# A change to a kernel

A Trainium2 kernel in raw Bass. Each change is traced through the code before it is run; then its result is given, and at the end why.

## The inputs

From the reference program:

~~~python
D_MODEL = 2048
BATCH = 1
SEQ = 512
DEPTH = 1
CHUNK = 64
HEAD_DIM = 64
EPS = 1e-6
MASK_VALUE = -1e30
A_Q_HEADS = 16
A_KV_HEADS = 4
A_GROUP = A_Q_HEADS // A_KV_HEADS
A_WINDOW = 128
A_WINDOW_CHUNKS = A_WINDOW // CHUNK
ROPE_THETA = 500000.0
ROT_DIM = HEAD_DIM // 4
B_HEADS = 16
B_LEFT_CHUNKS = 8
B_BAND = (B_LEFT_CHUNKS + 1) * CHUNK
REL_MIN = -(CHUNK - 1)
REL_MAX = 256
N_REL = REL_MAX - REL_MIN + 1
A_Q_W = A_Q_HEADS * HEAD_DIM
A_KV_W = A_KV_HEADS * HEAD_DIM
B_W = B_HEADS * HEAD_DIM
IN_W = A_Q_W + 2 * A_KV_W + 3 * B_W + 2 * D_MODEL
PEER_HEADS = 8
PEER_KEYS = 128
PEER_EXPERTS = PEER_KEYS * PEER_KEYS
PEER_QDIM = 256
PEER_HALF = PEER_QDIM // 2
PEER_TOPK = 16
TOKEN_BLOCK = 128
kernel_name = "hybrid_swa_sink_chunkrel_peer"
_drawn_inputs = setup_inputs
def setup_inputs(seed: int = 0) -> dict:
    key = jax.random.key(seed)
    ks = jax.random.split(key, 20)
    f32 = jnp.float32
    nrm = lambda k, shape, sc: jax.random.normal(k, shape, f32) * sc
    L = DEPTH
    return {
        'x': nrm(ks[0], (BATCH, SEQ, D_MODEL), 1.0),
        'norm1_gain': 1.0 + nrm(ks[1], (L, D_MODEL), 0.02),
        'w_in': nrm(ks[2], (L, D_MODEL, IN_W), D_MODEL ** -0.5),
        'b_gate': nrm(ks[3], (L, 2 * D_MODEL), 0.02),
        'q_norm_a': 1.0 + nrm(ks[4], (L, HEAD_DIM), 0.02),
        'k_norm_a': 1.0 + nrm(ks[5], (L, HEAD_DIM), 0.02),
        'attn_sinks': nrm(ks[6], (L, A_Q_HEADS), 0.5),
        'q_norm_b': 1.0 + nrm(ks[7], (L, HEAD_DIM), 0.02),
        'k_norm_b': 1.0 + nrm(ks[8], (L, HEAD_DIM), 0.02),
        'rel_bias': nrm(ks[9], (L, B_HEADS, N_REL), 0.1),
        'w_branch_a': nrm(ks[10], (L, A_Q_W, D_MODEL), A_Q_W ** -0.5),
        'w_branch_b': nrm(ks[11], (L, B_W, D_MODEL), B_W ** -0.5),
        'w_out': nrm(ks[12], (L, D_MODEL, D_MODEL), D_MODEL ** -0.5),
        'norm2_gain': 1.0 + nrm(ks[13], (L, D_MODEL), 0.02),
        'peer_w_query': nrm(ks[14], (L, D_MODEL, PEER_HEADS * PEER_QDIM), D_MODEL ** -0.5),
        'peer_sub_keys1': nrm(ks[15], (L, PEER_HEADS, PEER_KEYS, PEER_HALF), PEER_HALF ** -0.5),
        'peer_sub_keys2': nrm(ks[16], (L, PEER_HEADS, PEER_KEYS, PEER_HALF), PEER_HALF ** -0.5),
        'peer_down': nrm(ks[17], (L, PEER_EXPERTS, D_MODEL), D_MODEL ** -0.5),
        'peer_up': nrm(ks[18], (L, PEER_EXPERTS, D_MODEL), PEER_HEADS ** -0.5),
    }
def setup_inputs(seed=0):
    import zlib
    import numpy as np
    out = dict(_drawn_inputs(seed))
    spreads = {}
    factors = {'norm1_gain': 4.901,
     'b_gate': 8.0,
     'q_norm_a': 8.0,
     'k_norm_a': 7.778,
     'attn_sinks': 8.0,
     'q_norm_b': 8.0,
     'k_norm_b': 8.0,
     'rel_bias': 3.658,
     'norm2_gain': 8.0}
    for name, (base, spread) in spreads.items():
        noise = np.random.default_rng([zlib.crc32(name.encode()), seed]).standard_normal(out[name].shape)
        drawn = base * np.exp(spread * noise) if base else spread * noise
        out[name] = __import__('jax').numpy.asarray(drawn.astype(out[name].dtype))
    for name, factor in factors.items():
        out[name] = (out[name] * factor).astype(out[name].dtype)
    return out
~~~

## The kernel

This version passes the check below. Parts that the changes do not touch are left out, as marked.

~~~python
import numpy as np
import concourse.bass as bass
from concourse import mybir
from contextlib import ExitStack
D = 2048
S = 512
P = 128
CT = D // P
TT = S // P
HD = 64
EPS = 1e-6
A_PAIRS = 8
B_PAIRS = 8
A_QW, A_KVW, B_W = 1024, 256, 1024
N_GATE = 2 * CT
HEADS = 8
TOPK = 16
KEYS = 128
EXPERT_TILES = 128
GROUPS = EXPERT_TILES // 4
B_PRE = 0
B_ATT_A = 5
B_ATT_B = B_ATT_A + 4 * 7
B_EPI = B_ATT_B + 4 * 8
B_BRANCH = B_EPI + 3
B_OUT = B_BRANCH + 16
B_QUERY = B_OUT + 16
B_DOWN = B_QUERY + 16
B_UP = B_DOWN + EXPERT_TILES
N_BLOCKS = B_UP + 4 * GROUPS
DOWN_TOPK = 11
GATE_GROUPS = 16
GT = S // GATE_GROUPS
MAIN, AUX, SC, TR, YB = 0, 2, 3, 5, 7
F32, F32R, U32 = mybir.dt.float32, mybir.dt.float32r, mybir.dt.uint32
ACT = mybir.ActivationFunctionType
ALU = mybir.AluOpType
AX = mybir.AxisListType.X
C_G1, C_G2, C_BG, C_QA, C_KA, C_QB, C_KB, C_SINK, C_EPS, N_COLS = 0, 16, 32, 64, 65, 66, 67, 68, 84, 85
def need(eng, sem, value):
    if not (isinstance(value, int) and value <= 0):
        eng.wait_ge(sem, value)
def repeat(eng, n, body, first=0):
    body(first)
    if n - first == 2:
        body(first + 1)
    elif n - first > 2:
        with eng.Fori(first + 1, n) as i:
            body(i)
def build(nc, x_t, w_stream, small, keys_t, rel_ext, consts, out):
    ctx = ExitStack()
    with ctx:
        sem = lambda name: ctx.enter_context(nc.semaphore(name))
        K = 1024
        BASE = 16512
        def at(name, kb, cols, dt=F32):
            return nc.alloc_sbuf_tensor_at(name, [P, cols], dt, offset=BASE + int(kb * K))
        raw = [at(f"w_raw{s}", 8 * s, 2048) for s in range(2)]
        whi = [at(f"w_hi{s}", 16 + 8 * s, 2048, F32R) for s in range(2)]
        wlo = [at(f"w_lo{s}", 32 + 8 * s, 2048, F32R) for s in range(2)]
        cst = at("cst", 48, 6 * 128)
        ident, head_ones, rot_t, ones = (cst[:, 128 * k:128 * k + 128] for k in range(4))
        mask_a = at("mask_a", 51, 256)
        iota = at("iota", 52, 128)
        cols = at("cols", 52.5, N_COLS)
        qscaled = at("qscaled", 52.875, 2)
        xn_hi, xn_lo = at("xn_hi", 53, CT * S, F32R), at("xn_lo", 85, CT * S, F32R)
        y_hi, y_lo = at("y_hi", 53, CT * S, F32R), at("y_lo", 85, CT * S, F32R)
        h = at("h", 53, CT * S)
        s_all = at("s_all", 85, TT * 16 * KEYS)
        gate_buf = at("gate_buf", 85, KEYS * GT)
        oh2 = [at(f"oh2_{s}", 101 + 2 * s, 512, F32R) for s in range(2)]
        oh1 = at("oh1", 105, 512)
        g_oh = [at(f"g_oh_{s}", 107 + 4 * s, 1024, F32R) for s in range(2)]
        g_part = [at(f"g_part{s}", kb, 512) for s, kb in enumerate((115, 205))]
        act_hi = [at(f"act_hi{s}", 85 + 8 * s, 4 * S, F32R) for s in range(2)]
        act_lo = [at(f"act_lo{s}", 101 + 8 * s, 4 * S, F32R) for s in range(2)]
        x_raw = at("x_raw", 117, CT * S)
        y_all = at("y_all", 117, CT * S)
        mix_hi, mix_lo = at("mix_hi", 117, CT * S, F32R), at("mix_lo", 149, CT * S, F32R)
        hn_hi, hn_lo = at("hn_hi", 117, CT * S, F32R), at("hn_lo", 149, CT * S, F32R)
        q_st, k_st, q_at, k_at = (at(n, 149 + 2 * k, S) for k, n in enumerate(["q_st", "k_st", "q_at", "k_at"]))
        v_raw, v_st, v_at = (at(n, 157 + 2 * k, S) for k, n in enumerate(["v_raw", "v_st", "v_at"]))
        g_raw = [at(f"g_raw{s}", 163 + 2 * s, S) for s in range(3)]
# ... lines 85 to 88 left out
        bias = [at(f"bias{s}", 189 + 2 * s, S) for s in range(2)]
# ... lines 90 to 96 left out
        m1 = [at(f"m1_{s}", 197 + 2 * s, S) for s in range(2)]
        m2 = [at(f"m2_{s}", 201 + 2 * s, S) for s in range(2)]
        ss2, sq2, diag = (at(n, 181 + 2 * k, S) for k, n in enumerate(["ss2", "sq2", "diag"]))
        mean2, root2, newt2 = (at(n, 187 + k / 32, TT) for k, n in enumerate(["mean2", "root2", "newt2"]))
        keys = at("keys", 191, 16 * KEYS)
        q_sb = [at(f"q_sb{s}", 199 + 2 * s, S) for s in range(2)]
        hn_t = [at(f"hn_t{s}", 199 + 2 * s, S) for s in range(4)]
        gel_all = at("gel_all", 181, 4 * S)
        gel = [gel_all[:, S * s:S * (s + 1)] for s in range(4)]
        tk_in, tk_m, cand, cand_m, eq, prod = (
# ... lines 107 to 117 left out
        ps = ctx.enter_context(nc.psum_tensor("ps", [P, 8, 512], F32))
        bias_skew = nc.dram_tensor("bias_skew", [16, P * 640], F32).ap()
        gate_dram = nc.dram_tensor("gate_dram", [N_GATE, P, S], F32).ap()
        gel_dram = nc.dram_tensor("gel_dram", [GROUPS, P, 4 * S], F32).ap()
        g_dram = nc.dram_tensor("g_dram", [GATE_GROUPS, P, KEYS * GT], F32).ap()
# ... lines 123 to 127 left out
        hi_ready, lo_ready = sem("w_hi_ready"), sem("w_lo_ready")
        quarters = sem("mm_quarters")
        sq_acc, xsq, ss_mm = sem("sq_summed"), sem("x_squared"), sem("sum_over_features")
        x_log, x_guess, eps_ready = sem("x_log"), sem("x_rstd_guess"), sem("x_eps_ready")
        xhi_ready, xlo_ready = sem("x_hi_ready"), sem("x_lo_ready")
        hlo_pool = sem("hn_lo_odd_tiles")
        mean_ready, v_scaled = sem("mean_square_ready"), sem("values_scaled")
        qs_ready = sem("gains_scaled")
        tile_out = sem("tile_out")
# ... lines 137 to 146 left out
        gb_ready, sig_ready, mix_done = sem("gate_biased"), sem("gate_sigmoid"), sem("mix_done")
        xh_in, h_done, ss2_done, ss2_mm, y02 = sem("x_again"), sem("h_done"), sem("h_squares"), sem("h_sum"), sem("h_root")
        diag_ready, rstd2_mm = sem("h_rstd_diagonal"), sem("h_rstd_spread")
        hs_ready, hhi_ready, hlo_ready = sem("h_scaled"), sem("hn_hi_ready"), sem("hn_lo_ready")
        keys_in, qsb_ready, ks_mm, sall = sem("keys_in"), sem("query_sb"), sem("key_scores_mm"), sem("key_scores")
        gel_done, gel_out = sem("gelu_done"), sem("gelu_stored")
        tv_sub, tv_exp, tk_done, tk_tr = sem("top_shifted"), sem("top_exp"), sem("topk_done"), sem("topk_transposed")
# ... lines 154 to 159 left out
        def raw_count(base, j, i, per=4):
            return 16 * ((base + j) // 2 + 1) + 8 * per * i
        def skewed(head):
            return bias_skew[head, 127:127 + P * 639].rearrange("(p c) -> p c", c=639)[:, 0:512]
        @block.sync
        def _(sp):
            def load_x(k):
                sp.dma_start(x_raw[:, 2048 * k:2048 * (k + 1)], x_t[:, 2048 * k:2048 * (k + 1)]).then_inc(s_x[k], 16)
            sp.dma_start(raw[0][:, :], w_stream[0]).then_inc(raw_in[0], 16)
            load_x(0)
            load_x(1)
            load_x(2)
            sp.dma_start(raw[1][:, :], w_stream[1]).then_inc(raw_in[1], 16)
            load_x(3)
            def load(i):
                for s in range(2):
                    need(sp, hi_ready, 2 * i + s - 1)
                    need(sp, lo_ready, 2 * i + s - 1)
                    src = w_stream[2 * i + s] if isinstance(i, int) else w_stream[bass.ds(2 * i + s, 1)].rearrange("a p c -> (a p) c")
                    sp.dma_start(raw[s][:, :], src).then_inc(raw_in[s], 16)
            repeat(sp, N_BLOCKS // 2, load, 1)
            for f in range(CT):
                sp.wait_ge(acc_done, CT * (GROUPS - 1) + f + 1)
                sp.dma_start(out[:, S * f:S * (f + 1)], h[:, S * f:S * (f + 1)]).then_inc(s_out, 16)
            sp.wait_ge(s_out, 16 * CT)
        @block.gpsimd
        def _(pool):
            def split(i):
                for s in range(1 if isinstance(i, int) and i == 0 else 0, 2):
                    pool.wait_ge(hi_ready, 2 * i + s + 1)
                    nc.gpsimd.tensor_tensor(wlo[s][:, :], raw[s][:, :], whi[s][:, :].bitcast(F32),
                                            ALU.subtract).then_inc(lo_ready, 1)
            def low_odd(ring, hi_, lo_, hi_done, done):
                for c in range(1, CT, 2):
                    pool.wait_ge(hi_done, c + 1)
                    nc.gpsimd.tensor_tensor(lo_[:, S * c:S * (c + 1)], ring[c % 4][:, :],
                                            hi_[:, S * c:S * (c + 1)].bitcast(F32), ALU.subtract).then_inc(done, 1)
            pool.wait_ge(lo_ready, 1)
            split(0)
            with pool.Fori(1, B_QUERY // 2 + 1) as i:
                split(i)
            low_odd(hn_t, hn_hi, hn_lo, hhi_ready, hlo_pool)
            with pool.Fori(B_QUERY // 2 + 1, N_BLOCKS // 2) as i:
                split(i)
        @block.scalar
        def _(act):
            def hi(base, j, i=0, per=4):
                s = (base + j) % 2
                b = base + j + per * i
                act.wait_ge(raw_in[s], raw_count(base, j, i, per))
                need(act, quarters, 4 * (b - 1))
                nc.scalar.activation(whi[s][:, :], raw[s][:, :], ACT.Copy).then_inc(hi_ready, 1)
            def take(b, s, dst):
                act.wait_ge(quarters, 4 * b + 4)
                nc.scalar.activation(dst, ps[:, MAIN + s, :], ACT.Copy).then_inc(tile_out, 1)
            def square(b, src):
                act.wait_ge(tile_out, b + 1)
                nc.scalar.activation(sq[:, :], src, ACT.Square).then_inc(sq_ready, 1)
            def rsqrt_guess(t):
                act.wait_ge(mean_ready, t + 1)
                nc.scalar.activation(rst[:, :], var[:, :], ACT.Ln)
                act.drain()
                nc.scalar.activation(rst[:, :], rst[:, :], ACT.Exp, scale=-0.5).then_inc(var_ready, 1)
            def take_v(t, dst):
                act.wait_ge(vt_ready, t + 1)
                nc.scalar.activation(dst, ps[:, AUX, :], ACT.Copy).then_inc(v_sb, 1)
            def take_gate(b, s, slot, gi, stored):
                need(act, g_out[slot], 16 * stored)
                take(b, s, g_raw[slot][:, :])
                act.wait_ge(tile_out, b + 1)
                dst = gate_dram[gi] if isinstance(gi, int) else gate_dram[bass.ds(gi, 1)].rearrange("a p c -> (a p) c")
                act.dma_start(dst, g_raw[slot][:, :]).then_inc(g_out[slot], 16)
            def keys_of(kind, s):
                return min(s % 4 + 1, 2 if kind == "A" else 4)
# ... lines 234 to 250 left out
            def load_bias(head, slot):
                act.dma_start(bias[slot][:, :], skewed(head)).then_inc(bias_in[slot], 16)
# ... lines 253 to 390 left out
            def branches(i):
                act.wait_ge(ylo_ready, CT)
                need(act, mix_done, 4 * i)
                for f in range(4):
                    act.dma_start(g_in[f][:, :].rearrange("p (g t) -> p g t", g=2),
                                  gate_dram[bass.ds(8 * i + 2 * f, 2)].rearrange("g p t -> p g t")).then_inc(gin[f], 16)
                for f in range(4):
                    hi(B_BRANCH, f + 2, i)
                    act.wait_ge(gb_ready, 4 * i + f + 1)
                    nc.scalar.activation(g_in[f][:, :], g_in[f][:, :], ACT.Sigmoid).then_inc(sig_ready, 1)
            repeat(act, 4, branches)
            act.wait_ge(quarters, 4 * B_OUT)
            act.dma_start(h[:, :], x_t).then_inc(xh_in, 16)
            act.wait_ge(mix_done, 16)
            act.dma_start(keys[:, :], keys_t).then_inc(keys_in, 16)
            def project_out(i):
                for f in range(4):
                    hi(B_OUT, f + 2, i)
            repeat(act, 4, project_out)
            nc.scalar.activation(newt2[:, 0:1], cols[:, C_EPS:C_EPS + 1], ACT.Sqrt)
            act.drain()
            act.wait_ge(ss2_mm, 1)
            nc.scalar.activation(root2[:, :], ps[:, AUX, 0:TT], ACT.Sqrt, bias=cols[:, C_EPS:C_EPS + 1],
                                 scale=1.0 / D).then_inc(y02, 1)
            for c in range(CT):
                act.wait_ge(hs_ready, c + 1)
                nc.scalar.activation(hn_hi[:, S * c:S * (c + 1)], hn_t[c % 4][:, :], ACT.Copy).then_inc(hhi_ready, 1)
            def queries(i):
                for f in range(4):
                    t = 4 * i + f
                    act.wait_ge(quarters, 4 * (B_QUERY + t) + 4)
                    need(act, ks_mm, t - 1)
                    nc.scalar.activation(q_sb[f % 2][:, :], ps[:, MAIN + f % 2, :], ACT.Copy).then_inc(qsb_ready, 1)
                    hi(B_QUERY, f + 2, i)
            repeat(act, 4, queries)
            def gelus(i, extra=None):
                for e in range(4):
                    t = 4 * i + e
                    if extra:
                        extra(2 * e)
                        extra(2 * e + 1)
                    act.wait_ge(quarters, 4 * (B_DOWN + t) + 4)
                    if e == 0:
                        need(act, gel_out, 16 * i)
                    nc.scalar.activation(gel[e], ps[:, MAIN + e % 2, :], ACT.Gelu).then_inc(gel_done, 1)
                    hi(B_DOWN, e + 2, i)
                act.wait_ge(gel_done, 4 * i + 4)
                dst = gel_dram[i] if isinstance(i, int) else gel_dram[bass.ds(i, 1)].rearrange("a p c -> (a p) c")
                act.dma_start(dst, gel_all[:, :]).then_inc(gel_out, 16)
            repeat(act, DOWN_TOPK - 2, gelus)
# ... lines 441 to 443 left out
            act.wait_ge(tk_tr, 1)
            nc.scalar.activation(gt_hi[:, :].bitcast(F32R), ps[:, TR, :], ACT.Copy).then_inc(gthi_ready, 1)
            gelus(DOWN_TOPK - 1)
            def store_gates(g):
                act.wait_ge(g_sb, 8 * g + 8)
                dst = g_dram[g] if isinstance(g, int) else g_dram[bass.ds(g, 1)].rearrange("a p c -> (a p) c")
                act.dma_start(dst, gate_buf[:, :]).then_inc(g_dma, 16)
            def gelus_and_gates(i):
                g = i - DOWN_TOPK
# ... lines 453 to 466 left out
            def load_group(g, s):
                dst = gel_dram[g] if isinstance(g, int) else gel_dram[bass.ds(g, 1)].rearrange("a p c -> (a p) c")
                act.dma_start(gel_in[s][:, :], dst).then_inc(up_in[s], 16)
                act.dma_start(g_exp[s][:, :].rearrange("p (g c) -> p g c", g=GATE_GROUPS),
                              g_view[:, :, bass.ds(g, 1), :].rearrange("p g k c -> p (g k) c")).then_inc(up_in[s], 16)
            def act_high(n, s, e):
                act.wait_ge(a_mul, n + 1)
                nc.scalar.activation(act_hi[s][:, S * e:S * (e + 1)], gel_in[s][:, S * e:S * (e + 1)],
                                     ACT.Copy).then_inc(a_hi, 1)
# ... lines 476 to 503 left out
        def _(v):
            vec = nc.vector
            def newton(var_, rst_, newt_):
                vec.tensor_tensor(newt_[:, :], rst_[:, :], rst_[:, :], ALU.mult)
                v.drain()
                vec.tensor_tensor(newt_[:, :], newt_[:, :], var_[:, :], ALU.mult)
                v.drain()
                vec.tensor_scalar(newt_[:, :], newt_[:, :], -0.5, 1.5, ALU.mult, ALU.add)
                v.drain()
            def normed(t, dst, gain):
                v.wait_ge(var_ready, t + 1)
                newton(var, rst, newt)
                vec.scalar_tensor_tensor(out=dst, in0=dst, scalar=gain, in1=rst[:, :], op0=ALU.mult, op1=ALU.mult)
                v.drain()
                vec.tensor_tensor(dst, dst, newt[:, :], ALU.mult).then_inc(nrm_done, 1)
            def rope(t, src, dst):
                v.wait_ge(rot_ready, t + 1)
                vec.tensor_tensor(rope_t[:, :], ps[:, AUX, :], sin[:, :], ALU.mult)
                vec.tensor_tensor(dst, src, cos[:, :], ALU.mult)
                v.drain()
                vec.tensor_tensor(dst, dst, rope_t[:, :], ALU.add).then_inc(rope_done, 1)
# ... lines 525 to 549 left out
            def first_rstd():
                v.wait_ge(x_guess, 1)
                vec.tensor_tensor(newt[:, :], eps_x[:, :], rstd_x[:, :], ALU.mult)
                v.drain()
                vec.scalar_tensor_tensor(out=newt[:, :], in0=newt[:, :], scalar=-0.5 / EPS, in1=rstd_x[:, :],
                                         op0=ALU.mult, op1=ALU.mult)
                v.drain()
                vec.scalar_tensor_tensor(out=rstd_x[:, :], in0=newt[:, :], scalar=1.5, in1=rstd_x[:, :],
                                         op0=ALU.add, op1=ALU.mult)
                v.drain()
            def mean_square(t):
                v.wait_ge(ss_ready, t + 1)
                vec.scalar_tensor_tensor(out=var[:, :], in0=ps[:, AUX, :], scalar=1.0 / HD, in1=eps_x[:, :],
                                         op0=ALU.mult, op1=ALU.add).then_inc(mean_ready, 1)
                v.drain()
            def scale_v(n, b):
                v.wait_ge(tile_out, b + 1)
                vec.tensor_tensor(v_raw[:, :], v_raw[:, :], rstd_x[:, :], ALU.mult).then_inc(v_scaled, 1)
            def normed_tiles(src, gain, rstd, ring, hi_, lo_, scaled, hi_done, lo_done, lo_pool):
                def low(c):
                    v.wait_ge(hi_done, c + 1)
                    vec.tensor_tensor(lo_[:, S * c:S * (c + 1)], ring[c % 4][:, :],
                                      hi_[:, S * c:S * (c + 1)].bitcast(F32), ALU.subtract).then_inc(lo_done, 1)
                for c in range(CT):
                    if c >= 4 and c % 2:
                        v.wait_ge(lo_pool, c // 2 - 1)
                    elif c >= 4:
                        v.drain()
                    vec.scalar_tensor_tensor(out=ring[c % 4][:, :], in0=src[:, S * c:S * (c + 1)],
                                             scalar=cols[:, gain + c:gain + c + 1], in1=rstd,
                                             op0=ALU.mult, op1=ALU.mult).then_inc(scaled, 1)
                    if c >= 2 and c % 2 == 0:
                        low(c - 2)
                low(CT - 2)
            mean_square(0)
            normed(0, k_st[:, :], cols[:, C_KA:C_KA + 1])
            rope(0, k_st[:, :], ka[0][:, :])
# ... lines 587 to 627 left out
            def attended(a):
                v.wait_ge(s_pv, 8 * a + 8)
                vec.tensor_scalar(y_all[:, bass.ds(S * a, S)], ps[:, YB, :], 1.0, None, ALU.mult).then_inc(y_done, 1)
# ... lines 631 to 689 left out
            def branches(i):
# ... lines 691 to 701 left out
                for f in range(4):
# ... lines 703 to 705 left out
                    v.wait_ge(sig_ready, t + 1)
                    v.wait_ge(quarters, 4 * (B_BRANCH + 4 * i + 2 * (f // 2) + 1) + 2 * r + 2)
                    vec.tensor_tensor(m1[r][:, :], ps[:, bank, :], g_in[f][:, 0:S], ALU.mult)
                    vec.tensor_tensor(m2[r][:, :], ps[:, bank + 2, :], g_in[f][:, S:2 * S], ALU.mult)
# ... lines 710 to 714 left out
                    vec.tensor_tensor(mix_lo[:, bass.ds(S * t, S)], m1[r][:, :],
                                      mix_hi[:, bass.ds(S * t, S)].bitcast(F32), ALU.subtract).then_inc(mix_done, 1)
                v.drain()
            repeat(v, 4, branches)
            vec.memset(ss2[:, :], 0.0)
            v.wait_ge(xh_in, 16)
            def project_out(i):
                for f in range(4):
                    t = 4 * i + f
                    hf = h[:, bass.ds(S * t, S)]
                    v.drain()
                    v.wait_ge(quarters, 4 * (B_OUT + t) + 4)
                    vec.tensor_tensor(hf, ps[:, MAIN + f % 2, :], hf, ALU.add).then_inc(h_done, 1)
                    v.drain()
                    vec.tensor_tensor(sq2[:, :], hf, hf, ALU.mult)
                    v.drain()
                    vec.tensor_tensor(ss2[:, :], ss2[:, :], sq2[:, :], ALU.add).then_inc(ss2_done, 1)
            repeat(v, 4, project_out)
            v.wait_ge(y02, 1)
            vec.reciprocal(root2[:, :], root2[:, :])
            vec.tensor_scalar(mean2[:, :], ps[:, AUX, 0:TT], 1.0 / D, EPS, ALU.mult, ALU.add)
# ... lines 736 to 744 left out
            vec.tensor_tensor(diag[:, :].rearrange("p (i c) -> p i c", i=TT),
                              ident.rearrange("p (o c) -> p o c", o=1).to_broadcast([P, TT, P]),
                              root2[:, :].rearrange("p (i o) -> p i o", o=1).to_broadcast([P, TT, P]),
                              ALU.mult).then_inc(diag_ready, 1)
            v.wait_ge(rstd2_mm, 1)
            normed_tiles(h, C_G2, ps[:, YB, :], hn_t, hn_hi, hn_lo, hs_ready, hhi_ready, hlo_ready, hlo_pool)
            s_view = s_all[:, :].rearrange("p (i c) -> p i c", i=TT)
            def queries(i):
                for f in range(4):
                    t = 4 * i + f
                    v.wait_ge(ks_mm, t + 1)
                    vec.tensor_scalar(s_view[:, :, bass.ds(KEYS * t, KEYS)],
                                      ps[:, SC + f % 2, :].rearrange("p (i c) -> p i c", i=TT), 1.0, None,
                                      ALU.mult).then_inc(sall, 1)
            repeat(v, 4, queries)
            v.drain()
            def top16(src, spare, vals, idx):
                for s_, sp_, v_, i_ in zip(src, spare, vals, idx):
                    vec.max(v_[:, 0:8], s_)
# ... lines 764 to 774 left out
            def spread(a, n):
                return a.rearrange("p (k o) -> p k o", o=1).to_broadcast([P, TOPK, n])
            def tiled(a, n):
                return a.rearrange("p (o k) -> p o k", o=1).to_broadcast([P, n, TOPK])
# ... lines 779 to 821 left out
            def gates_out(g, q):
                v.wait_ge(gp_ready, 8 * g + q + 1)
                if q == 0:
                    need(v, g_dma, 16 * g)
                r = q % 2
                low_part = ps[:, SC + 2 * r:SC + 2 * r + 2, :].rearrange("p b (t h k) -> p h (b t) k", t=2, h=2)[:, 1]
                vec.tensor_tensor(gate_buf[:, :].rearrange("p (k t) -> p t k", t=GT)[:, 4 * q:4 * q + 4, :],
                                  low_part, quad(g_part[r]), ALU.add).then_inc(g_sb, 1)
# ... lines 830 to 848 left out
            def product(n, s, e):
                vec.tensor_tensor(gel_in[s][:, S * e:S * (e + 1)].rearrange("p (g t) -> p g t", g=GATE_GROUPS),
                                  gel_in[s][:, S * e:S * (e + 1)].rearrange("p (g t) -> p g t", g=GATE_GROUPS),
                                  g_exp[s][:, :].rearrange("p (g k t) -> p g k t", k=4, t=GT)[:, :, e, :],
                                  ALU.mult).then_inc(a_mul, 1)
            def low(n, s, e):
                v.wait_ge(a_hi, n + 1)
                vec.tensor_tensor(act_lo[s][:, S * e:S * (e + 1)], gel_in[s][:, S * e:S * (e + 1)],
                                  act_hi[s][:, S * e:S * (e + 1)].bitcast(F32), ALU.subtract).then_inc(a_lo, 1)
# ... lines 858 to 883 left out
        def _(pe):
            mm = nc.tensor.matmul
            def stream(b, s, tiles, extras=None, before=None):
                pe.wait_ge(lo_ready, b + 1)
                extras = extras or {}
                n = 0
                per = 16 // len(tiles)
                for k, (bank, free, rhs) in enumerate(tiles):
                    if free:
                        need(pe, *free)
                    for c in range(per):
                        if before and k == 0:
                            pe.wait_ge(*before(c))
                        w = slice(P * (per * k + c), P * (per * k + c + 1))
                        hi_, lo_ = rhs[c]
                        for lhs, r in ((whi[s], hi_), (whi[s], lo_), (wlo[s], hi_)):
                            m = mm(ps[:, bank, :], lhs[:, w], r, start=(n % (3 * per) == 0),
                                   stop=(n % (3 * per) == 3 * per - 1))
                            n += 1
                            if n % 12 == 0:
                                m.then_inc(quarters, 1)
                            for work in extras.get(n, ()):
                                work()
            def operand(hi_t, lo_t, c0=0, n=CT):
                return [(hi_t[:, S * c:S * (c + 1)], lo_t[:, S * c:S * (c + 1)]) for c in range(c0, c0 + n)]
            def sum_heads(t, waits=()):
                for w in waits:
                    need(pe, *w)
                pe.wait_ge(sq_ready, t + 1)
                mm(ps[:, AUX, :], head_ones, sq[:, :], start=True, stop=True).then_inc(ss_ready, 1)
            def rotate(t, norm, src):
                pe.wait_ge(nrm_done, norm + 1)
                mm(ps[:, AUX, :], rot_t, src, start=True, stop=True).then_inc(rot_ready, 1)
            def turn_v(t, waits=()):
                for w in waits:
                    need(pe, *w)
                pe.wait_ge(v_scaled, t + 1)
                for i in range(TT):
                    m = nc.tensor.transpose(ps[:, AUX, P * i:P * (i + 1)], v_raw[:, P * i:P * (i + 1)], ident)
                m.then_inc(vt_ready, 1)
            xn = operand(xn_hi, xn_lo)
            def proj(b, s, extras=None, before=None):
                stream(b, s, [(MAIN + s, (tile_out, b - 1), xn)], extras, before)
            def sum_features():
                pe.wait_ge(sq_acc, CT)
                mm(ps[:, AUX, :], ones, sq[:, :], start=True, stop=True).then_inc(ss_mm, 1)
            halves = lambda even, odd: lambda c: ((even, odd)[c % 2], c // 2 + 1)
            proj(0, 0, before=lambda c: (xlo_ready, c + 1))
            pe.wait_ge(s_const, 80)
            proj(1, 1, {30: [sum_features]})
# ... lines 934 to 939 left out
                def where(u):
                    hf, i = u // 4, u % 4
                    return hf, i, range(max(0, i - 1) if kind == "A" else 0, i + 1)
# ... lines 943 to 969 left out
            def with_steps(kind, G, a, blocks, extra, first, gap):
                plan = [dict() for _ in blocks]
                todo = [(first + gap * k, (lambda k=k: step(kind, G, k, a))) for k in range(10)] + list(extra)
                for pos, work in todo:
                    j = min((pos - 1) // 48, len(blocks) - 1)
                    plan[j].setdefault(pos - 48 * j, []).append(work)
                for (b, s), extras in zip(blocks, plan):
                    proj(b, s, extras)
            def pair_a(i, n0, G, more=()):
                n, a = n0 + i, n0 - 1 + i
                b = B_ATT_A + 4 * (n0 - 1) + 4 * i
                with_steps("A", G, a, [(b + j, (1 + j) % 2) for j in range(4)],
                           [(76, lambda: sum_heads(2 + n, [(v_sb, 2), (rope_done, 2 + n)])),
                            (130, lambda: rotate(2 + n, 2 + n, q_st[:, :])), *more], 12, 18)
# ... lines 984 to 988 left out
            def pair_b(i, n0, kind):
                n, a = n0 + i, n0 - 1 + i
                b = B_ATT_B + 4 * (n0 - 8) + 4 * i
                t = 10 + 2 * (n - 8)
                free = [(rope_done, 10)] if kind == "A" else [(v_sb, 2 + n - 8)]
                with_steps(kind, 1, a, [(b + j, (1 + j) % 2) for j in range(4)],
                           [(76, lambda: sum_heads(t, free)),
                            (124, lambda: sum_heads(t + 1, [(var_ready, t + 1)])),
                            (168, lambda: turn_v(2 + n - 8, [(var_ready, t + 2)]))], 12, 18)
# ... lines 998 to 1002 left out
            def branches(i):
                for jj in range(2):
                    for side, rhs in enumerate((ya, yb)):
                        stream(B_BRANCH + 4 * i + 2 * jj + side, side,
                               [(4 * jj + 2 * side + ff, (mix_done, 4 * i + 2 * jj - 2), rhs) for ff in range(2)],
                               before=(lambda c, side=side: (ylo_ready, 1 + 8 * side + c)) if jj == 0 else None)
            repeat(pe, 4, branches)
            mixed = operand(mix_hi, mix_lo)
            def project_out(i):
                pe.wait_ge(mix_done, CT - 2)
                for f in range(4):
                    t = 4 * i + f
                    stream(B_OUT + t, f % 2, [(MAIN + f % 2, (h_done, t - 1), mixed)],
                           before=(lambda c: (mix_done, c + 1)) if f == 0 else None)
            repeat(pe, 4, project_out)
            pe.wait_ge(ss2_done, CT)
            for i in range(TT):
                m = mm(ps[:, AUX, i:i + 1], ss2[:, P * i:P * (i + 1)], ones[:, 0:1], start=True, stop=True)
            m.then_inc(ss2_mm, 1)
            pe.wait_ge(diag_ready, 1)
            mm(ps[:, YB, :], ones, diag[:, :], start=True, stop=True).then_inc(rstd2_mm, 1)
            hn = operand(hn_hi, hn_lo)
            pe.wait_ge(keys_in, 16)
            def key_scores(t, r):
                pe.wait_ge(qsb_ready, t + 1)
                need(pe, sall, t - 1)
                for i in range(TT):
                    m = mm(ps[:, SC + r, P * i:P * (i + 1)], q_sb[r][:, P * i:P * (i + 1)],
                           keys[:, bass.ds(KEYS * t, KEYS)], start=True, stop=True)
                m.then_inc(ks_mm, 1)
            def queries(i):
                for f in range(4):
                    t = 4 * i + f
                    before = halves(hlo_ready, hlo_pool) if f == 0 else None
                    last = {} if isinstance(t, int) and t == 0 else {24: [lambda t=t, f=f: key_scores(t - 1, (f + 1) % 2)]}
                    stream(B_QUERY + t, f % 2, [(MAIN + f % 2, (qsb_ready, t - 1), hn)], last, before)
            repeat(pe, 4, queries)
            pe.wait_ge(qsb_ready, CT)
            key_scores(CT - 1, 1)
            def down(i, gates=None):
                for e in range(4):
                    t = 4 * i + e
                    extras = {}
                    if gates:
                        extras = {12: [lambda e=e: gates(2 * e)], 36: [lambda e=e: gates(2 * e + 1)]}
                    stream(B_DOWN + t, e % 2, [(MAIN + e % 2, (gel_done, t - 1), hn)], extras)
            repeat(pe, DOWN_TOPK - 1, down)
            pe.wait_ge(tk_done, 1)
            for bank, src in ((TR, tv_all), (TR + 1, i1_all), (YB, i2_all)):
# ... lines 1052 to 1057 left out
                def gates(q):
                    n, r = 8 * g + q, q % 2
                    pe.wait_ge(oh_ready, n + 1)
                    need(pe, g_sb, n - 1)
                    for t in range(4):
                        both = slice(2 * KEYS * (t % 2), 2 * KEYS * (t % 2 + 1))
                        m = mm(ps[:, SC + 2 * r + t // 2, both], oh2[r][:, KEYS * t:KEYS * (t + 1)],
                               g_oh[r][:, 2 * KEYS * t:2 * KEYS * (t + 1)], start=True, stop=True)
                    m.then_inc(g_mm, 1)
# ... lines 1067 to 1070 left out
            def up(i):
                for gg in range(2):
                    g = 2 * i + gg
                    rhs = operand(act_hi[gg], act_lo[gg], 0, 4)
                    pe.wait_ge(a_lo, 4 * g + 4)
                    for q in range(4):
                        if q == 1:
                            pe.wait_ge(gel_done, EXPERT_TILES)
                        stream(B_UP + 4 * g + q, q % 2,
                               [((4 * q + d + 2) % 8, (acc_done, CT * g + 4 * q + d - 7), rhs) for d in range(4)])
            repeat(pe, GROUPS // 2, up)
_INS = ["x_t", "w_stream", "small", "keys_t", "rel_ext", "consts"]
# ... lines 1083 to 1108 left out
    def tiles(m):
        return m.reshape(CT, P, -1, P).transpose(2, 1, 0, 3).reshape(-1, P, 2048)
# ... lines 1111 to 1114 left out
    kb, vb, ga, gb = qb + 8, qb + 16, qb + 24, qb + 24 + CT
# ... lines 1116 to 1122 left out
    for b, src in enumerate(order):
# ... lines 1124 to 1145 left out
def kernel(**inputs):
    import concourse.bacc as bacc
    from concourse.bass_utils import run_bass_kernel_spmd
    arrays = lay_out({k: np.asarray(v) for k, v in inputs.items()})
    nc = bacc.Bacc("TRN2", target_bir_lowering=False, num_devices=1)
    args = [nc.dram_tensor(n, arrays[n].shape, F32, kind="ExternalInput").ap() for n in _INS]
    out = nc.dram_tensor("out", (P, CT * S), F32, kind="ExternalOutput").ap()
    build(nc, *args, out)
    got = run_bass_kernel_spmd(nc, [arrays], core_ids=[0]).results[0]["out"]
    return np.ascontiguousarray(got.reshape(P, CT, S).transpose(2, 1, 0).reshape(1, S, D))
~~~

## The check

Each version is built for the chip and then run in the instruction-level simulator with its race detector on. The run must end, and the outputs must be finite and agree with the reference within bounds. A version can fail by a data race, a semaphore race, a deadlock, NaN or inf, wrong values, a read of memory that it has not written, or a refusal by the build. The simulator fills memory that was never written with NaN and refuses most reads of bytes that still belong to an earlier tile.

## Change 1, to the kernel above

~~~diff
--- before.py
+++ after.py
@@ -58,7 +58,7 @@
         raw = [at(f"w_raw{s}", 8 * s, 2048) for s in range(2)]
         whi = [at(f"w_hi{s}", 16 + 8 * s, 2048, F32R) for s in range(2)]
         wlo = [at(f"w_lo{s}", 32 + 8 * s, 2048, F32R) for s in range(2)]
-        cst = at("cst", 48, 6 * 128)
+        cst = at("cst", 48, 4 * 128)
         ident, head_ones, rot_t, ones = (cst[:, 128 * k:128 * k + 128] for k in range(4))
         mask_a = at("mask_a", 51, 256)
         iota = at("iota", 52, 128)
@@ -67,18 +67,18 @@
         xn_hi, xn_lo = at("xn_hi", 53, CT * S, F32R), at("xn_lo", 85, CT * S, F32R)
         y_hi, y_lo = at("y_hi", 53, CT * S, F32R), at("y_lo", 85, CT * S, F32R)
         h = at("h", 53, CT * S)
-        s_all = at("s_all", 85, TT * 16 * KEYS)
-        gate_buf = at("gate_buf", 85, KEYS * GT)
-        oh2 = [at(f"oh2_{s}", 101 + 2 * s, 512, F32R) for s in range(2)]
-        oh1 = at("oh1", 105, 512)
-        g_oh = [at(f"g_oh_{s}", 107 + 4 * s, 1024, F32R) for s in range(2)]
-        g_part = [at(f"g_part{s}", kb, 512) for s, kb in enumerate((115, 205))]
-        act_hi = [at(f"act_hi{s}", 85 + 8 * s, 4 * S, F32R) for s in range(2)]
-        act_lo = [at(f"act_lo{s}", 101 + 8 * s, 4 * S, F32R) for s in range(2)]
+        s_all = at("s_all", 149, TT * 16 * KEYS)
+        gate_buf = at("gate_buf", 149, KEYS * GT)
+        oh2 = [at(f"oh2_{s}", 165 + 2 * s, 512, F32R) for s in range(2)]
+        oh1 = at("oh1", 169, 512)
+        g_oh = [at(f"g_oh_{s}", 171 + 4 * s, 1024, F32R) for s in range(2)]
+        g_part = [at(f"g_part{s}", kb, 512) for s, kb in enumerate((179, 205))]
+        act_hi = [at(f"act_hi{s}", 149 + 8 * s, 4 * S, F32R) for s in range(2)]
+        act_lo = [at(f"act_lo{s}", 165 + 8 * s, 4 * S, F32R) for s in range(2)]
         x_raw = at("x_raw", 117, CT * S)
         y_all = at("y_all", 117, CT * S)
         mix_hi, mix_lo = at("mix_hi", 117, CT * S, F32R), at("mix_lo", 149, CT * S, F32R)
-        hn_hi, hn_lo = at("hn_hi", 117, CT * S, F32R), at("hn_lo", 149, CT * S, F32R)
+        hn_hi, hn_lo = at("hn_hi", 85, CT * S, F32R), at("hn_lo", 117, CT * S, F32R)
         q_st, k_st, q_at, k_at = (at(n, 149 + 2 * k, S) for k, n in enumerate(["q_st", "k_st", "q_at", "k_at"]))
         v_raw, v_st, v_at = (at(n, 157 + 2 * k, S) for k, n in enumerate(["v_raw", "v_st", "v_at"]))
         g_raw = [at(f"g_raw{s}", 163 + 2 * s, S) for s in range(3)]
@@ -97,10 +97,10 @@
         m1 = [at(f"m1_{s}", 197 + 2 * s, S) for s in range(2)]
         m2 = [at(f"m2_{s}", 201 + 2 * s, S) for s in range(2)]
         ss2, sq2, diag = (at(n, 181 + 2 * k, S) for k, n in enumerate(["ss2", "sq2", "diag"]))
-        mean2, root2, newt2 = (at(n, 187 + k / 32, TT) for k, n in enumerate(["mean2", "root2", "newt2"]))
+        mean2, root2, newt2 = (at(n, 203 + k / 32, TT) for k, n in enumerate(["mean2", "root2", "newt2"]))
         keys = at("keys", 191, 16 * KEYS)
         q_sb = [at(f"q_sb{s}", 199 + 2 * s, S) for s in range(2)]
-        hn_t = [at(f"hn_t{s}", 199 + 2 * s, S) for s in range(4)]
+        rstd_h = at("rstd_h", 50, S)
         gel_all = at("gel_all", 181, 4 * S)
         gel = [gel_all[:, S * s:S * (s + 1)] for s in range(4)]
         tk_in, tk_m, cand, cand_m, eq, prod = (
@@ -130,7 +130,6 @@
         sq_acc, xsq, ss_mm = sem("sq_summed"), sem("x_squared"), sem("sum_over_features")
         x_log, x_guess, eps_ready = sem("x_log"), sem("x_rstd_guess"), sem("x_eps_ready")
         xhi_ready, xlo_ready = sem("x_hi_ready"), sem("x_lo_ready")
-        hlo_pool = sem("hn_lo_odd_tiles")
         mean_ready, v_scaled = sem("mean_square_ready"), sem("values_scaled")
         qs_ready = sem("gains_scaled")
         tile_out = sem("tile_out")
@@ -147,7 +146,8 @@
         gb_ready, sig_ready, mix_done = sem("gate_biased"), sem("gate_sigmoid"), sem("mix_done")
         xh_in, h_done, ss2_done, ss2_mm, y02 = sem("x_again"), sem("h_done"), sem("h_squares"), sem("h_sum"), sem("h_root")
         diag_ready, rstd2_mm = sem("h_rstd_diagonal"), sem("h_rstd_spread")
-        hs_ready, hhi_ready, hlo_ready = sem("h_scaled"), sem("hn_hi_ready"), sem("hn_lo_ready")
+        hhi_ready, hlo_ready, rstd_h_ready = sem("h_hi_ready"), sem("h_lo_ready"), sem("h_rstd_ready")
+        down_out, pre_ready = sem("down_out_of_psum"), sem("down_scaled")
         keys_in, qsb_ready, ks_mm, sall = sem("keys_in"), sem("query_sb"), sem("key_scores_mm"), sem("key_scores")
         gel_done, gel_out = sem("gelu_done"), sem("gelu_stored")
         tv_sub, tv_exp, tk_done, tk_tr = sem("top_shifted"), sem("top_exp"), sem("topk_done"), sem("topk_transposed")
@@ -189,17 +189,25 @@
                     pool.wait_ge(hi_ready, 2 * i + s + 1)
                     nc.gpsimd.tensor_tensor(wlo[s][:, :], raw[s][:, :], whi[s][:, :].bitcast(F32),
                                             ALU.subtract).then_inc(lo_ready, 1)
-            def low_odd(ring, hi_, lo_, hi_done, done):
-                for c in range(1, CT, 2):
-                    pool.wait_ge(hi_done, c + 1)
-                    nc.gpsimd.tensor_tensor(lo_[:, S * c:S * (c + 1)], ring[c % 4][:, :],
-                                            hi_[:, S * c:S * (c + 1)].bitcast(F32), ALU.subtract).then_inc(done, 1)
+            def low(b, s):
+                pool.wait_ge(hi_ready, b + 1)
+                nc.gpsimd.tensor_tensor(wlo[s][:, :], raw[s][:, :], whi[s][:, :].bitcast(F32),
+                                        ALU.subtract).then_inc(lo_ready, 1)
+            def scale_down(i):
+                for e in range(4):
+                    t = 4 * i + e
+                    low(B_DOWN + t + 1, (e + 1) % 2)
+                    pool.wait_ge(down_out, t + 1)
+                    nc.gpsimd.tensor_tensor(gel[e], gel[e], rstd_h[:, :], ALU.mult).then_inc(pre_ready, 1)
             pool.wait_ge(lo_ready, 1)
             split(0)
-            with pool.Fori(1, B_QUERY // 2 + 1) as i:
+            with pool.Fori(1, B_DOWN // 2) as i:
                 split(i)
-            low_odd(hn_t, hn_hi, hn_lo, hhi_ready, hlo_pool)
-            with pool.Fori(B_QUERY // 2 + 1, N_BLOCKS // 2) as i:
+            low(B_DOWN, 0)
+            pool.wait_ge(rstd_h_ready, 1)
+            repeat(pool, GROUPS, scale_down)
+            low(B_UP + 1, 1)
+            with pool.Fori(B_UP // 2 + 1, N_BLOCKS // 2) as i:
                 split(i)
         @block.scalar
         def _(act):
@@ -403,18 +411,11 @@
             act.dma_start(h[:, :], x_t).then_inc(xh_in, 16)
             act.wait_ge(mix_done, 16)
             act.dma_start(keys[:, :], keys_t).then_inc(keys_in, 16)
-            def project_out(i):
-                for f in range(4):
-                    hi(B_OUT, f + 2, i)
-            repeat(act, 4, project_out)
-            nc.scalar.activation(newt2[:, 0:1], cols[:, C_EPS:C_EPS + 1], ACT.Sqrt)
-            act.drain()
-            act.wait_ge(ss2_mm, 1)
-            nc.scalar.activation(root2[:, :], ps[:, AUX, 0:TT], ACT.Sqrt, bias=cols[:, C_EPS:C_EPS + 1],
-                                 scale=1.0 / D).then_inc(y02, 1)
-            for c in range(CT):
-                act.wait_ge(hs_ready, c + 1)
-                nc.scalar.activation(hn_hi[:, S * c:S * (c + 1)], hn_t[c % 4][:, :], ACT.Copy).then_inc(hhi_ready, 1)
+            for t in range(CT):
+                hi(B_OUT, t + 2)
+                act.wait_ge(h_done, t + 1)
+                nc.scalar.activation(hn_hi[:, S * t:S * (t + 1)], h[:, S * t:S * (t + 1)], ACT.Identity,
+                                     scale=cols[:, C_G2 + t:C_G2 + t + 1]).then_inc(hhi_ready, 1)
             def queries(i):
                 for f in range(4):
                     t = 4 * i + f
@@ -422,6 +423,10 @@
                     need(act, ks_mm, t - 1)
                     nc.scalar.activation(q_sb[f % 2][:, :], ps[:, MAIN + f % 2, :], ACT.Copy).then_inc(qsb_ready, 1)
                     hi(B_QUERY, f + 2, i)
+                    if isinstance(t, int) and t == 0:
+                        act.wait_ge(ss2_mm, 1)
+                        nc.scalar.activation(root2[:, :], ps[:, AUX, 0:TT], ACT.Sqrt, bias=cols[:, C_EPS:C_EPS + 1],
+                                             scale=1.0 / D).then_inc(y02, 1)
             repeat(act, 4, queries)
             def gelus(i, extra=None):
                 for e in range(4):
@@ -432,8 +437,10 @@
                     act.wait_ge(quarters, 4 * (B_DOWN + t) + 4)
                     if e == 0:
                         need(act, gel_out, 16 * i)
-                    nc.scalar.activation(gel[e], ps[:, MAIN + e % 2, :], ACT.Gelu).then_inc(gel_done, 1)
+                    nc.scalar.activation(gel[e], ps[:, MAIN + e % 2, :], ACT.Copy).then_inc(down_out, 1)
                     hi(B_DOWN, e + 2, i)
+                    act.wait_ge(pre_ready, t + 1)
+                    nc.scalar.activation(gel[e], gel[e], ACT.Gelu).then_inc(gel_done, 1)
                 act.wait_ge(gel_done, 4 * i + 4)
                 dst = gel_dram[i] if isinstance(i, int) else gel_dram[bass.ds(i, 1)].rearrange("a p c -> (a p) c")
                 act.dma_start(dst, gel_all[:, :]).then_inc(gel_out, 16)
@@ -565,22 +572,6 @@
             def scale_v(n, b):
                 v.wait_ge(tile_out, b + 1)
                 vec.tensor_tensor(v_raw[:, :], v_raw[:, :], rstd_x[:, :], ALU.mult).then_inc(v_scaled, 1)
-            def normed_tiles(src, gain, rstd, ring, hi_, lo_, scaled, hi_done, lo_done, lo_pool):
-                def low(c):
-                    v.wait_ge(hi_done, c + 1)
-                    vec.tensor_tensor(lo_[:, S * c:S * (c + 1)], ring[c % 4][:, :],
-                                      hi_[:, S * c:S * (c + 1)].bitcast(F32), ALU.subtract).then_inc(lo_done, 1)
-                for c in range(CT):
-                    if c >= 4 and c % 2:
-                        v.wait_ge(lo_pool, c // 2 - 1)
-                    elif c >= 4:
-                        v.drain()
-                    vec.scalar_tensor_tensor(out=ring[c % 4][:, :], in0=src[:, S * c:S * (c + 1)],
-                                             scalar=cols[:, gain + c:gain + c + 1], in1=rstd,
-                                             op0=ALU.mult, op1=ALU.mult).then_inc(scaled, 1)
-                    if c >= 2 and c % 2 == 0:
-                        low(c - 2)
-                low(CT - 2)
             mean_square(0)
             normed(0, k_st[:, :], cols[:, C_KA:C_KA + 1])
             rope(0, k_st[:, :], ka[0][:, :])
@@ -718,18 +709,37 @@
             repeat(v, 4, branches)
             vec.memset(ss2[:, :], 0.0)
             v.wait_ge(xh_in, 16)
-            def project_out(i):
+            def residual(t, f):
+                v.wait_ge(quarters, 4 * (B_OUT + t) + 4)
+                hf = h[:, bass.ds(S * t, S)]
+                vec.tensor_tensor(hf, ps[:, MAIN + f % 2, :], hf, ALU.add).then_inc(h_done, 1)
+                v.drain()
+            def add_square(t):
+                hf = h[:, bass.ds(S * t, S)]
+                vec.tensor_tensor(sq2[:, :], hf, hf, ALU.mult)
+                v.drain()
+                vec.tensor_tensor(ss2[:, :], ss2[:, :], sq2[:, :], ALU.add).then_inc(ss2_done, 1)
+                v.drain()
+            def low_h(c):
+                v.wait_ge(hhi_ready, c + 1)
+                vec.scalar_tensor_tensor(out=hn_lo[:, S * c:S * (c + 1)], in0=h[:, S * c:S * (c + 1)],
+                                         scalar=cols[:, C_G2 + c:C_G2 + c + 1],
+                                         in1=hn_hi[:, S * c:S * (c + 1)].bitcast(F32),
+                                         op0=ALU.mult, op1=ALU.subtract).then_inc(hlo_ready, 1)
+            v.drain()
+            with v.Fori(0, 3) as i:
                 for f in range(4):
-                    t = 4 * i + f
-                    hf = h[:, bass.ds(S * t, S)]
-                    v.drain()
-                    v.wait_ge(quarters, 4 * (B_OUT + t) + 4)
-                    vec.tensor_tensor(hf, ps[:, MAIN + f % 2, :], hf, ALU.add).then_inc(h_done, 1)
-                    v.drain()
-                    vec.tensor_tensor(sq2[:, :], hf, hf, ALU.mult)
-                    v.drain()
-                    vec.tensor_tensor(ss2[:, :], ss2[:, :], sq2[:, :], ALU.add).then_inc(ss2_done, 1)
-            repeat(v, 4, project_out)
+                    residual(4 * i + f, f)
+                    add_square(4 * i + f)
+            for t in range(12, CT - 1):
+                residual(t, t % 4)
+                add_square(t)
+            v.wait_ge(quarters, 4 * B_QUERY)
+            low_h(0)
+            residual(CT - 1, 3)
+            for c in range(1, CT):
+                low_h(c)
+            add_square(CT - 1)
             v.wait_ge(y02, 1)
             vec.reciprocal(root2[:, :], root2[:, :])
             vec.tensor_scalar(mean2[:, :], ps[:, AUX, 0:TT], 1.0 / D, EPS, ALU.mult, ALU.add)
@@ -747,14 +757,15 @@
                               root2[:, :].rearrange("p (i o) -> p i o", o=1).to_broadcast([P, TT, P]),
                               ALU.mult).then_inc(diag_ready, 1)
             v.wait_ge(rstd2_mm, 1)
-            normed_tiles(h, C_G2, ps[:, YB, :], hn_t, hn_hi, hn_lo, hs_ready, hhi_ready, hlo_ready, hlo_pool)
+            vec.tensor_scalar(rstd_h[:, :], ps[:, YB, :], 1.0, None, ALU.mult).then_inc(rstd_h_ready, 1)
             s_view = s_all[:, :].rearrange("p (i c) -> p i c", i=TT)
             def queries(i):
                 for f in range(4):
                     t = 4 * i + f
                     v.wait_ge(ks_mm, t + 1)
-                    vec.tensor_scalar(s_view[:, :, bass.ds(KEYS * t, KEYS)],
-                                      ps[:, SC + f % 2, :].rearrange("p (i c) -> p i c", i=TT), 1.0, None,
+                    vec.tensor_tensor(s_view[:, :, bass.ds(KEYS * t, KEYS)],
+                                      ps[:, SC + f % 2, :].rearrange("p (i c) -> p i c", i=TT),
+                                      root2[:, :].rearrange("p (i o) -> p i o", o=1).to_broadcast([P, TT, KEYS]),
                                       ALU.mult).then_inc(sall, 1)
             repeat(v, 4, queries)
             v.drain()
@@ -927,7 +938,6 @@
             def sum_features():
                 pe.wait_ge(sq_acc, CT)
                 mm(ps[:, AUX, :], ones, sq[:, :], start=True, stop=True).then_inc(ss_mm, 1)
-            halves = lambda even, odd: lambda c: ((even, odd)[c % 2], c // 2 + 1)
             proj(0, 0, before=lambda c: (xlo_ready, c + 1))
             pe.wait_ge(s_const, 80)
             proj(1, 1, {30: [sum_features]})
@@ -1015,12 +1025,14 @@
                     stream(B_OUT + t, f % 2, [(MAIN + f % 2, (h_done, t - 1), mixed)],
                            before=(lambda c: (mix_done, c + 1)) if f == 0 else None)
             repeat(pe, 4, project_out)
-            pe.wait_ge(ss2_done, CT)
-            for i in range(TT):
-                m = mm(ps[:, AUX, i:i + 1], ss2[:, P * i:P * (i + 1)], ones[:, 0:1], start=True, stop=True)
-            m.then_inc(ss2_mm, 1)
-            pe.wait_ge(diag_ready, 1)
-            mm(ps[:, YB, :], ones, diag[:, :], start=True, stop=True).then_inc(rstd2_mm, 1)
+            def sum_h():
+                pe.wait_ge(ss2_done, CT)
+                for i in range(TT):
+                    m = mm(ps[:, AUX, i:i + 1], ss2[:, P * i:P * (i + 1)], ones[:, 0:1], start=True, stop=True)
+                m.then_inc(ss2_mm, 1)
+            def spread_rstd():
+                pe.wait_ge(diag_ready, 1)
+                mm(ps[:, YB, :], ones, diag[:, :], start=True, stop=True).then_inc(rstd2_mm, 1)
             hn = operand(hn_hi, hn_lo)
             pe.wait_ge(keys_in, 16)
             def key_scores(t, r):
@@ -1033,8 +1045,10 @@
             def queries(i):
                 for f in range(4):
                     t = 4 * i + f
-                    before = halves(hlo_ready, hlo_pool) if f == 0 else None
+                    before = (lambda c: (hlo_ready, c + 1)) if isinstance(t, int) and t == 0 else None
                     last = {} if isinstance(t, int) and t == 0 else {24: [lambda t=t, f=f: key_scores(t - 1, (f + 1) % 2)]}
+                    if isinstance(t, int) and t == 1:
+                        last = {12: [sum_h], 24: last[24], 40: [spread_rstd]}
                     stream(B_QUERY + t, f % 2, [(MAIN + f % 2, (qsb_ready, t - 1), hn)], last, before)
             repeat(pe, 4, queries)
             pe.wait_ge(qsb_ready, CT)
@@ -1045,7 +1059,7 @@
                     extras = {}
                     if gates:
                         extras = {12: [lambda e=e: gates(2 * e)], 36: [lambda e=e: gates(2 * e + 1)]}
-                    stream(B_DOWN + t, e % 2, [(MAIN + e % 2, (gel_done, t - 1), hn)], extras)
+                    stream(B_DOWN + t, e % 2, [(MAIN + e % 2, (down_out, t - 1), hn)], extras)
             repeat(pe, DOWN_TOPK - 1, down)
             pe.wait_ge(tk_done, 1)
             for bank, src in ((TR, tv_all), (TR + 1, i1_all), (YB, i2_all)):
@@ -1075,7 +1089,7 @@
                     pe.wait_ge(a_lo, 4 * g + 4)
                     for q in range(4):
                         if q == 1:
-                            pe.wait_ge(gel_done, EXPERT_TILES)
+                            pe.wait_ge(down_out, EXPERT_TILES)
                         stream(B_UP + 4 * g + q, q % 2,
                                [((4 * q + d + 2) % 8, (acc_done, CT * g + 4 * q + d - 7), rhs) for d in range(4)])
             repeat(pe, GROUPS // 2, up)
~~~

### Trace

1. The hunks, in order.
 - `cst` shrinks from 6*128 to 4*128 columns.
 - `s_all`, `gate_buf`, `oh2`, `oh1`, `g_oh`, `g_part[0]`, `act_hi` and `act_lo` move up 64 KiB, into 149..181.
 - `hn_hi` moves to 85 and `hn_lo` to 117.
 - `mean2`/`root2`/`newt2` move from 187 to 203. `hn_t` goes; `rstd_h` comes at 50.
 - `hlo_pool` and `hs_ready` go; `rstd_h_ready`, `down_out` and `pre_ready` come.
 - Pool: `low_odd` goes; `low` and `scale_down` come.
 - ACT: `hn_hi` is made during project-out, the root is taken after query 0, and `gelus` becomes copy, scale, gelu.
 - DVE: `residual`, `add_square`, `low_h`, `rstd_h`, and scores times `root2`.
 - PE: `sum_h` and `spread_rstd` run inside query block 1; `gel_done` waits become `down_out`.

2. `cst`: four 128-column views use 512 columns, 2 KiB, 48..50. Does anything use columns 512..767? The printed views stop at `range(4)`. The constant loads and `shape_constants` are left out, so a full-width copy into `cst` cannot be excluded or shown. `rstd_h` takes 50..52 and covers `mask_a` at 51..52; `iota` starts at 52. The `rstd_h` write follows `rstd2_mm`, long after the attention blocks that use the mask. No printed line fails.

3. Lifetimes at 85..149. `hn_hi` (32 KiB, 85..117) lies over `y_lo`. ACT writes it after `act.wait_ge(quarters, 4 * B_OUT)`, which means all branch streams are done. `hn_lo` (117..149) lies over `mix_hi`, still read by project-out. The first `low_h(0)` comes after `v.wait_ge(quarters, 4 * B_QUERY)`, the count after all of blocks 84..99. That closes the overwrite.

4. Lifetimes at 149..181. `s_all` lies over `mix_lo`; its first write waits `ks_mm` 1, in query block 1, after project-out. `gate_buf` 149..165, `oh2` 165..169, `oh1` 169..171, `g_oh` 171..179 and `g_part[0]` 179..181 tile without overlap, at the same offsets relative to `s_all`, `act_hi` and `act_lo` as before. The down streams now read 85..149, disjoint. Where `gel_in` and `g_exp` lie is left out; a place at 117..149 would fit only for loads that come after the down streams and one at 149..181 would not, and the printed lines do not tell.

5. Small tiles at 203. `m2[1]` is 203..205, read by DVE before `mix_done` 16, which ACT awaited. `q_sb` ends at 203. Thus `root2` survives through the queries, clear of both; its last reader is the score product. The old place 187 would have fallen in `gel_all` 181..189; the new one does not.

6. DVE project-out. `v.drain()` follows the `ss2` memset. `Fori(0, 3)` covers t=0..11 and Python covers 12..14, each with a drain between the write of `hf`, its square and the sum. Then come `low_h(0)`, `residual(15, 3)`, `low_h(1..15)` and `add_square(15)`: `ss2_done` totals 16 and `h_done` 16. Does the late `residual(15)` lock anything? PE block 99 needs `h_done` 14, given by t=13. ACT at t=0 gives `hhi_ready` 1 after `h_done` 1, so `low_h(0)` proceeds. ACT at t=15 waits `h_done` 16, given by `residual(15)`, whose wait for block 99 is already met. No cycle.

7. ACT splits. `hi(B_OUT, t + 2)` for t=0..15 makes blocks 86..101, and queries begin with block 102. At t=15 it waits `quarters` 400, met without any query block. Each hi waits block b-2 done, so `whi` is free. `ACT.Identity` has a [128,1] SBUF scale, which the Trainium skill's ScalarE page allows as a pointer operand. DVE then subtracts that rounded high part from the same product, so hi plus lo represents h times gain.

8. PE bank reuse without a printed free wait. Query 0 uses bank 0, last holding block 98; `need(qsb_ready, -1)` emits nothing. Is `residual(14)` done reading? `before` waits `hlo_ready` 1, incremented by `low_h(0)` after `residual(14)` and its drain: ordered. Query 1 uses bank 1 (block 99, read by `residual(15)`); the wait on `hlo_ready` 16 in query 0 follows that residual on DVE. Closed. Inside the later `Fori`, t is symbolic and `before` is None, and all low parts were awaited in the first trip.

9. The root chain. In query 1, `sum_h` at n=12 waits `ss2_done` 16; DVE gives it after `low_h(15)`, needing nothing from query 1. `ss2_mm` follows; ACT, after query 0's copy and `hi` 102 (which waits `quarters` 404, query 0 done), takes the root from bank 2 and gives `y02`. DVE reads bank 2 only after `y02`, so those two reads do not collide. `key_scores(0)` at 24 needs `qsb_ready` 1, already given. `spread_rstd` at 40 waits `diag_ready`, which depends on none of the later work. It writes bank 7; the query streams use banks 0 and 1 and the scores 3 and 4. No accumulation group shares a bank with these extras.

10. Scores. `key_scores` puts token p of tile i on partition p, columns 128*i; `root2[p, i]` comes from `ss2` columns 128*i through the ones vector, the same index. The broadcast is [P, TT, KEYS], matching the output. Only one tensor input is in PSUM, as the Trainium skill's PSUM page requires. The reciprocal root scales a linear result, so the value equals the normalised one up to rounding.

11. Pool block count. `Fori(1, 58)` makes blocks 2..115, then `low(116, 0)`. `scale_down` at t=0 makes 117 (slot 1), at t=64 block 181 (slot 1), at t=127 block 244 (slot 0). Then comes `low(245, 1)`, then i=123..185 for 246..371. Every block is made once, parity correct. Overwriting `wlo` is safe: `hi_ready` 118+t implies hi(117+t), which waited for block 115+t on PE.

12. Down cycle. At t, ACT waits block 116+t, copies (`down_out` t+1), makes hi 118+t, waits `pre_ready` t+1, then Gelu. Pool at t first needs hi 117+t, made in ACT step t-1 (or at query 15 for t=0), then `down_out` t+1. Does SP close a cycle? The load of block 118+t needs `lo_ready` 117+t, Pool step t-1. PE block 116+t needs `lo_ready` 117+t and `down_out` t-1, both earlier. No cycle, also at t=127 with hi 245. The gate extras, where seen, hang on PE extras within block t, not on Gelu t; `high_part` and `gelus_and_gates` are partly left out.

13. Data in `gel[e]`: ACT copy, Pool product, ACT Gelu, all in SBUF and joined by `down_out` and `pre_ready`. Pool reads `rstd_h` after `rstd_h_ready`. The store waits `gel_done` 4i+4, and the next group's first copy waits `gel_out` 16*(i+1). Old `ss2`/`diag` bytes were read by PE in query 1, complete before. Scaling comes before the nonlinearity, as needed.

14. Up. Banks 0 and 1 are reused at q=1 after `down_out` 128, meaning every PSUM copy is done; the Gelu works in SBUF, so this wait suffices. Bank 7 is rewritten for `i2_all` only after `tk_done`, after DVE's `rstd_h` read. Removed waits on `hlo_pool` go with their ring.

15. Forecast. No printed line gives a fault. The riskiest new access is PE's write of banks 0 and 1 in queries 0 and 1 without a direct wait; `hlo_ready` after the residuals closes it. What remains open is only unseen: the `cst` load width, the places of `gel_in` and `g_exp`, and the gate extras. A pass is the forecast.

Verdict before the run: it passes the check (chance of passing: 80 in 100).

### Result

The version passed the check.

## Why change 1 passed

A near version failed with a data race:

~~~text
RaceCondition: Single-core race (core 0)
WRITE(gel_all_140) without proper synchronization with prior op READ(root2_134) which is DVE instruction #1236, but this WRITE is only synchronized with DVE instructions through #1234.
Prior Instruction I-3621 : DVE TensorTensor out=[dt.float32@s_all_65_set:R[DVE_tmp_3626][[8192, 128], [2048, 4], [1, 128]]] in=[dt.float32@ps_set+2048:[[4096, 128], [1, 512]], dt.float32@root2_134_set:[[4, 128], [1, 4], [0, 128]]] op=AluOpType.mult  update:S[key_scores]++1
[cut]
~~~

From that version to this one:

~~~diff
--- before.py
+++ after.py
@@ -98,5 +98,5 @@
         m2 = [at(f"m2_{s}", 201 + 2 * s, S) for s in range(2)]
         ss2, sq2, diag = (at(n, 181 + 2 * k, S) for k, n in enumerate(["ss2", "sq2", "diag"]))
-        mean2, root2, newt2 = (at(n, 187 + k / 32, TT) for k, n in enumerate(["mean2", "root2", "newt2"]))
+        mean2, root2, newt2 = (at(n, 203 + k / 32, TT) for k, n in enumerate(["mean2", "root2", "newt2"]))
         keys = at("keys", 191, 16 * KEYS)
         q_sb = [at(f"q_sb{s}", 199 + 2 * s, S) for s in range(2)]
~~~

The easiest place to break was the lifetime of `root2`. The change gives it a late reader: the score product now multiplies by `root2`, up to the last query. At its old place, 187 KiB, `root2` lies inside `gel[3]` (187..189 of `gel_all` 181..189).

Nothing orders the last products with ACT's write there. PE's last link is `need(pe, sall, t - 1)` in `key_scores(15)`, which covers 14 of the 16 products. `pre_ready` adds nothing, because Pool only waited for `rstd_h_ready`, which comes before the products.

The near version's message names this pair: a WRITE of `gel_all` against the READ of `root2` by DVE #1236, ordered only through #1234. The gap of two fits products 14 and 15. The writer is cut off and is likely ACT's `ACT.Copy` into `gel[3]`.

The differing line, `at(n, 203 + k / 32, TT)`, moves the tile out of `gel_all`. `m2[1]`, the earlier tenant at 203..205, was last read before `mix_done` 16, on which ACT waits.

In the kernel before the change, 187 was safe. The last read of `root2` built `diag`, and `diag_ready` ordered that read before PE and the down blocks. The rule is the checker's, from the message: a write needs proper synchronization with another engine's earlier read of the same bytes.

The trace in hindsight. The forecast was right. Step 5 decided it: "The old place 187 would have fallen in `gel_all` 181..189; the new one does not." It gave the place without the missing order (14 of 16 products covered). Step 15 ranked the reuse of PSUM banks 0 and 1 as riskiest; the near run points to `root2` instead.

The recounts hold: blocks 86..101, `quarters` 400 and 404, Pool blocks 2..115, 117..244 and 246..371.

Steps 2, 4 and 12 left doubts on left-out lines: the `cst` load width, the places of `gel_in` and `g_exp`, and the gate extras. The pass settles these for the checker; the chip was not run.

To carry over. When a change gives a small tile a later reader, recheck every tile that shares its bytes, and count how many of those late reads the next writer's semaphore chain really covers; a wait on `t - 1` leaves the last reads uncovered.
